# A change to a kernel

A Trainium2 kernel in Tile. Each change is traced through the code before it is run; then its result is given, and at the end why.

## The inputs

From the reference program:

~~~python
D_MODEL = 1024
BATCH = 1
SEQ = 1024
DEPTH = 2
CTX_LEN = 256
GRID_W = 64
BLOCK = 128
WINDOW = 128
ROPE_BASE = 10000.0
EPS = 1e-6
N_MOD = 6
D_FF = 4 * D_MODEL
A_HEADS = 4
A_HEAD_DIM = D_MODEL // 8
A_WIDTH = A_HEADS * A_HEAD_DIM
A_GATES = 4 * A_HEADS
B_HEADS = 8
B_KV_HEADS = 2
B_HEAD_DIM = D_MODEL // 16
B_WIDTH = B_HEADS * B_HEAD_DIM
B_KV_WIDTH = B_KV_HEADS * B_HEAD_DIM
AB_IN = 4 * A_WIDTH + A_GATES + B_WIDTH + 2 * B_KV_WIDTH
AB_OUT = A_WIDTH + B_WIDTH
C_HEADS = 8
C_KV_HEADS = 2
C_HEAD_DIM = D_MODEL // 8
C_WIDTH = C_HEADS * C_HEAD_DIM
C_KV_WIDTH = C_KV_HEADS * C_HEAD_DIM
C_IN = C_WIDTH + 2 * C_KV_WIDTH
kernel_name = 'hybrid_mlstm_swa_axial_gqa_dit'
_drawn_inputs = setup_inputs
def setup_inputs(seed: int = 0) -> dict:
    key = jax.random.key(seed)
    ks = jax.random.split(key, 24)
    n_even = (DEPTH + 1) // 2
    n_odd = DEPTH // 2
    f32 = jnp.float32
    nrm = lambda k, shape, scale: jax.random.normal(k, shape, f32) * scale
    gain = lambda k, shape: 1.0 + 0.05 * jax.random.normal(k, shape, f32)
    gate_b = jnp.concatenate([
        nrm(ks[9], (n_even, A_HEADS), 0.1),
        jax.random.uniform(ks[10], (n_even, A_HEADS), f32, 3.0, 6.0),
        nrm(ks[11], (n_even, A_HEADS), 0.1),
        jax.random.uniform(ks[12], (n_even, A_HEADS), f32, 3.0, 6.0)], axis=-1)
    return {
        'x': nrm(ks[0], (BATCH, SEQ, D_MODEL), 1.0),
        'c': nrm(ks[1], (BATCH, D_MODEL), 1.0),
        'ctx': nrm(ks[2], (BATCH, CTX_LEN, D_MODEL), 1.0),
        'c_ctx': nrm(ks[3], (D_MODEL,), 1.0),
        'ada_w': nrm(ks[4], (DEPTH, D_MODEL, N_MOD * D_MODEL), 0.5 * D_MODEL ** -0.5),
        'ada_b': nrm(ks[5], (DEPTH, N_MOD * D_MODEL), 0.02),
        'norm1_g': gain(ks[6], (DEPTH, D_MODEL)),
        'norm2_g': gain(ks[7], (DEPTH, D_MODEL)),
        'ab_w_in': nrm(ks[8], (n_even, D_MODEL, AB_IN), D_MODEL ** -0.5),
        'ab_gate_b': gate_b,
        'mlstm_norm_g': gain(ks[13], (n_even, A_WIDTH)),
        'swa_q_norm_g': gain(ks[14], (n_even, B_HEAD_DIM)),
        'swa_k_norm_g': gain(ks[15], (n_even, B_HEAD_DIM)),
        'swa_sink': nrm(ks[16], (n_even, B_HEADS), 0.5),
        'ab_w_out': nrm(ks[17], (n_even, AB_OUT, D_MODEL), AB_OUT ** -0.5),
        'c_w_in': nrm(ks[18], (n_odd, D_MODEL, C_IN), D_MODEL ** -0.5),
        'c_q_norm_g': gain(ks[19], (n_odd, C_HEAD_DIM)),
        'c_k_norm_g': gain(ks[20], (n_odd, C_HEAD_DIM)),
        'c_w_out': nrm(ks[21], (n_odd, C_WIDTH, D_MODEL), C_WIDTH ** -0.5),
        'mlp_w1': nrm(ks[22], (DEPTH, D_MODEL, D_FF), D_MODEL ** -0.5),
        'mlp_w2': nrm(ks[23], (DEPTH, D_FF, D_MODEL), D_FF ** -0.5),
    }
def setup_inputs(seed=0):
    import zlib
    import numpy as np
    out = dict(_drawn_inputs(seed))
    spreads = {}
    factors = {'norm1_g': 3.507,
     'mlstm_norm_g': 8.0,
     'swa_q_norm_g': 8.0,
     'swa_k_norm_g': 8.0,
     'swa_sink': 8.0,
     'c_q_norm_g': 8.0,
     'c_k_norm_g': 8.0}
    for name, (base, spread) in spreads.items():
        noise = np.random.default_rng([zlib.crc32(name.encode()), seed]).standard_normal(out[name].shape)
        drawn = base * np.exp(spread * noise) if base else spread * noise
        out[name] = __import__('jax').numpy.asarray(drawn.astype(out[name].dtype))
    for name, factor in factors.items():
        out[name] = (out[name] * factor).astype(out[name].dtype)
    return out
~~~

## The kernel

This version passes the check below. Parts that the changes do not touch are left out, as marked.

~~~python
from collections import deque
from itertools import chain
from contextlib import ExitStack, nullcontext
from types import SimpleNamespace
import concourse.bass as bass
import concourse.tile as tile
from concourse import mybir
from concourse._compat import with_exitstack
F32 = mybir.dt.float32
F32R = mybir.dt.float32r
BF16 = mybir.dt.bfloat16
AF = mybir.ActivationFunctionType
# ... lines 13 to 15 left out
DRAM = bass.MemoryType.DRAM
P = 128
D = 1024
ND = D // P
CTX = 256
LAT = 1024
T = CTX + LAT
NT = T // P
# ... lines 24 to 26 left out
LGS = [(256, 512, 0), (768, 512, 0)]
NFF = 4 * D // P
V_C = 0
V_AB = V_C + 16
V_N1 = V_AB + 96
# ... lines 32 to 57 left out
PG = 1024
H = PG // 2
NF = 8592
class Area:
    def __init__(self, big=None, base=0, end=None):
        self.big, self.at, self.end, self.tags = big, base, end, {}
    def place(self, tag, aps):
        self.tags[tag] = [list(aps), 0]
    def tile(self, shape, dtype, tag, name=None, bufs=1):
        n = 1
        for k in shape[1:]:
            n *= k
        if tag not in self.tags:
            self.place(tag, cuts(self.big, n, *(self.at + i * n for i in range(bufs))))
            self.at += n * bufs
            assert self.end is None or self.at <= self.end, (tag, self.at)
        t = self.tags[tag]
        ap = t[0][t[1] % len(t[0])][: shape[0], :n]
        t[1] += 1
        if len(shape) > 2:
            names = [f"d{i}" for i in range(len(shape) - 1)]
            ap = ap.rearrange(
                f"p ({' '.join(names)}) -> p {' '.join(names)}", **dict(zip(names[:-1], shape[1:-1]))
            )
        return ap
def cuts(big, n, *offs):
    return [big[:, o : o + n] for o in offs]
# ... lines 85 to 87 left out
    def tile(self, tag, name=None, shape=(P, 512)):
        b, i = self.tags[tag]
        self.tags[tag][1] += 1
        b = b[i % len(b)]
        return self.big[: shape[0], b * 512 : b * 512 + shape[1]]
class Kernel:
    def __init__(self, ctx, tc, a, out):
        self.ctx, self.tc, self.nc, self.a, self.out = ctx, tc, tc.nc, a, out
    def pool(self, ctx, name, **kw):
        kw.setdefault("bufs", 1)
        return ctx.enter_context(self.tc.tile_pool(name=name, reuse_waits="tile", **kw))
    def area(self, base, end=None):
        return Area(self.F, base, end)
    def banks(self, **tags):
        return Banks(self.psum, **tags)
    def arena(self):
        self.F = self.pool(self.ctx, "fp").tile([P, NF], F32, tag="F", name="F")
        self.px = self.pool(self.ctx, "px")
        self.ph = self.pool(self.ctx, "ph")
        wp = self.pool(self.ctx, "pw")
# ... lines 108 to 120 left out
    def consts(self):
# ... lines 122 to 129 left out
        self.asel2 = cp.tile([P, 2], F32, tag="asel2", name="asel2")
        nc.vector.tensor_tensor(self.asel2, self.asel[:, 0:2], self.asel[:, 2:4], op=ALU.add)
        self.ones = cp.tile([P, P], F32, tag="ones", name="ones")
        nc.vector.memset(self.ones, 1.0)
# ... lines 134 to 138 left out
        for name, v in (("eps", EPS), ("zero", 0.0), ("one", 1.0), ("q64", -0.5 * 4.1588830833596715), ("q128", -0.5 * 4.852030263919617)):
            t = cp.tile([P, 1], F32, tag="k" + name, name="k" + name)
            nc.vector.memset(t, v)
            self.kc[name] = t
        self.mod = [cp.tile([P, 48, 2], F32, tag=f"mod{l}", name=f"mod{l}") for l in range(2)]
        self.gs = {}
# ... lines 145 to 228 stand in the diff
        t = self.cp.tile([P, ND, 2], F32, tag=f"gs{layer}{which}", name=f"gs{layer}{which}")
        g = self.v((V_N1 if which == 1 else V_N2) + 8 * layer, 8)
        m = self.mod[layer][:, (i + 1) * 8 : (i + 2) * 8, :]
        for vv in range(1 if (layer, which) == (1, 2) else 2):
            nc.vector.scalar_tensor_tensor(t[:, :, vv], m[:, :, vv], 1.0, g, op0=ALU.add, op1=ALU.mult)
        self.gs[layer, which] = t
    def silu_c(self):
# ... lines 236 to 241 left out
        self.cs = cp.tile([P, ND, 32], F32, tag="cs", name="cs")
        nc.gpsimd.memset(self.cs, 0.0)
        nc.vector.tensor_tensor(
            self.cs[:, :, 0:2], c.rearrange("p (k v) -> p k v", v=2), e.rearrange("p (k v) -> p k v", v=2), op=ALU.mult
# ... lines 246 to 254 left out
    def norm_stats(self, g, tp, psp, pstag):
        nc = self.nc
        t0, n, vv = g
        acc = []
        for j in range(ND):
            s = tp.tile([P, 512], F32, tag="nt", name="nsq", bufs=self.nt_bufs)
            nc.scalar.activation(s[:, :n], self.x[j][:, t0 : t0 + n], AF.Square)
            eng = nc.gpsimd if j in (1, 5) else nc.vector
            while len(acc) > 1 - j % 2 and acc and (j % 2):
                eng.tensor_tensor(s[:, :n], s[:, :n], acc.pop()[:, :n], op=ALU.add)
                eng = nc.vector
            acc.append(s)
        return self.norm_rms(g, tp, psp.tile(pstag, "nps"), acc[0])
    def sum_steps(self, g, tp, ps, dst=None):
# ... lines 269 to 280 left out
    def keep_first(self, g, rs, layer, j, parts=True):
# ... lines 282 to 297 left out
    def norm_apply(self, g, rs, layer, which, tp, chunks=range(ND), three=True):
# ... lines 299 to 302 left out
    def apply_first(self, g, rs, layer, which, tp, j, three=True):
# ... lines 304 to 307 left out
        nc.vector.scalar_tensor_tensor(
            t, self.x[j][:, t0 : t0 + n], self.gs[layer, which][:, j, vv : vv + 1], rs[:, :n],
# ... lines 310 to 315 left out
    def apply_second(self, g, layer, which, j, t, three=True):
# ... lines 317 to 319 left out
        lo = self.hlo[:, j, t0 : t0 + n]
        if j % 2 and three:
            nc.gpsimd.tensor_tensor(lo, t, h.bitcast(F32), op=ALU.subtract)
        else:
            sh = self.shift_of(g, layer, which, j)
            nc.vector.scalar_tensor_tensor(lo, t, sh, h.bitcast(F32), op0=ALU.add, op1=ALU.subtract)
# ... lines 326 to 332 stand in the diff
        w.place("whi", [self.W[i][:, :PG] for i in slots])
        w.place("wlo", [self.W[i][:, PG:] for i in slots])
        return w
    def unit(self, wp, src, n=1024, eng=None, place=None):
        nc = self.nc
        if place:
            raw, hi, lo = place
        else:
            raw, hi, lo = (wp.tile([P, 1024], F32, tag=x) for x in ("raw", "whi", "wlo"))
        nc.sync.dma_start(raw[:, :n], src)
        self.split(hi[:, :n], lo[:, :n], raw[:, :n], eng or nc.gpsimd)
        return hi, lo
    def mm3(self, ps, pairs):
        nc = self.nc
        n = len(pairs)
        for i, ((sh, sl), (mh, ml)) in enumerate(pairs):
# ... lines 349 to 351 left out
    def proj(self, psp, tag, w, t0, n):
        hi, lo = w
        ps = psp.tile(tag, "pj")
# ... lines 355 to 405 left out
    def qk_norm(self, ps, t0, n, vv, tabs, g, hd, qscale, tp, ss):
        nc = self.nc
        st = self.qk_first(ps, t0, n, None if vv else tabs, hd, tp)
# ... lines 409 to 420 left out
    def mlp(self, layer, groups, save, begin, slots, filler=None, after=None):
        dr = self.pool(self.ctx, f"hd{layer}", space=DRAM)
        tile = lambda tag, n: [dr.tile([P, n], F32, tag=f"{tag}{layer}_{b}", name=f"{tag}{layer}_{b}") for b in range(NFF // 2)]
        hd = tile("hd", 9 * H), tile("hc", 2 * CTX) if len(groups) > 2 else None
        tp, queue = Area(), deque()
# ... lines 426 to 428 left out
    def mlp_hidden(self, layer, groups, hds, begin, slots, tp, feed, filler):
        nc, a = self.nc, self.a
        F, W = self.F, self.W
        ctx = groups[2:]
        c0, c1 = (slice(t0, t0 + n) for t0, n, _ in LGS)
        psp = self.banks(A=(0, 1, 2, 3, 4, 5), N=(7, 6) if ctx else (6, 7))
        parts = [W[i][:, o : o + PG] for i in slots[:5] for o in (PG, 0)]
        hd, hc = hds
        tp.place("raw", cuts(F, PG, 0, PG, 2 * PG))
        tp.place("op", parts)
# ... lines 439 to 446 stand in the diff
        x = self.x
        nat = lambda j, c: (self.hhi[:, j, c], self.hlo[:, j, c])
        J = range(4)
        B11, B21, B22, T3 = [nat(j, c0) for j in J], [nat(j + 4, c0) for j in J], [nat(j + 4, c1) for j in J], [nat(j, c1) for j in J]
        T1 = [(self.hid_places[j], self.hid_places[j + 4]) for j in J]
        T2, T4 = [], []
        def op(src):
            o = tp.tile([P, PG], F32R, tag="op")
            o = o[:, :H], o[:, H:]
            self.split(*o, src, nc.gpsimd)
            return o
        def raws(b):
            r = []
            for f in range(2):
                t = tp.tile([P, PG], F32, tag="raw")
# ... lines 462 to 464 left out
        def sums(b, A, w):
# ... lines 466 to 489 left out
        def prod(ps, w, B, first=True, last=True):
# ... lines 491 to 496 left out
        def bank(n=512):
            return psp.tile("A", "m1")[:, :n]
        def temp(n=512):
            return tp.tile([P, n], F32, tag="u")
        def finish(src, u, dst=None):
# ... lines 502 to 507 left out
        def direct(f, w, g, tag="uc", later=None):
            t0, n, _ = g
# ... lines 510 to 530 left out
        def row_sums(b, h11, h12, h22, eng=nc.vector):
# ... lines 532 to 564 left out
        def start():
# ... lines 566 to 568 left out
            todo = deque((b, x) for b in range(2) for x in r[b][2 * (1 - b) :])
# ... lines 570 to 580 left out
            S, held, k, drains = {}, deque(), [], deque()
            def one_left(n):
                while len(drains) > n:
                    drains.popleft()()
# ... lines 585 to 594 left out
            with self.tc.manual_schedule(engines={E.PE, E.DVE, E.Activation, E.Pool}):
# ... lines 596 to 606 left out
                for b in range(2):
                    for f in range(2):
# ... lines 609 to 614 left out
                        k.append(tp.tile([P, H], F32, tag="kept"))
# ... lines 616 to 624 left out
                steps = sums(2, S, R[2])
                turns = iter((4, 6, 1, 1) if ctx else (1, 1, 1, 1))
                for b in range(2):
                    for f in range(2):
# ... lines 629 to 633 left out
                        if held:
                            first_done()
                        one_left(int(not ctx))
                        drains.append(lambda ps=ps, b=b, f=f: second_done(ps, b, f))
                        one_left(int(bool(ctx)))
                        beside(next(turns))
                        if ctx and (b, f) in ((0, 1), (1, 0)):
                            next(steps)
                        elif not ctx and (b, f) == (0, 0):
                            next(steps)
                            next(steps)
                        elif not ctx and b:
                            for _ in range((4, 2)[f]):
                                next(steps)
                for g in ctx:
                    for f in range(4):
                        direct(f, A[f // 2][2 * (f % 2) : 2 * (f % 2) + 2], g, "kept", drains)
                        one_left(int(f < 3))
                        beside(1)
                        next(steps)
                one_left(0)
# ... lines 655 to 661 stand in the diff
                tp.place("raw", cuts(F, PG, 0, PG, 2 * PG, 6 * PG))
            for _ in steps:
                pass
            return S
        def pair(b, A, nxt):
            f0, f1 = 2 * b, 2 * b + 1
            def step():
                next(nxt, None)
            def fill(k):
                if filler and b > k:
                    next(filler(fp, psp, "N"), None)
            ps, t = bank(), temp()
            prod(ps, A["11"], B11)
            nc.scalar.activation(t, ps, AF.Copy)
# ... lines 676 to 735 left out
        def ahead():
# ... lines 737 to 741 left out
            eng = nc.gpsimd
# ... lines 743 to 762 left out
        def load(b):
            if b < NFF // 2 and b not in R:
                R[b] = raws(b)
        A = start()
# ... lines 767 to 769 left out
        for b in range(2, NFF // 2):
            B = {}
# ... lines 772 to 785 left out
    def mlp_feed(self, layer, hds, tp, queue):
# ... lines 787 to 789 left out
        L, R = slice(0, H), slice(H, PG)
        nb = NFF // 2
        kinds = ("14", "56", "27", "3", "C") if hc else ("14", "3", "27", "56")
        steps = [(k, b) for k in kinds for b in range({"3": nb // 2, "C": NFF}.get(k, nb))]
        ready = {}
        def load(t, src, behind=False):
            t = t if len(src.shape) == 2 else t.rearrange("p (k n) -> p k n", k=src.shape[1])
            with self.tc.issue_after(fd.mark.ins) if behind and hc else nullcontext():
                nc.sync.dma_start(t, src)
        def load_a(k):
# ... lines 800 to 804 left out
            w = [tp.tile([P, PG], F32, tag="raw")]
# ... lines 806 to 813 left out
            else:
                e = int(kind == "27")
                w.append(tp.tile([P, PG], F32, tag="raw")[:, :H])
# ... lines 817 to 822 left out
                t = None if b % 2 else tp.tile([P, H], F32, tag="bc")
# ... lines 824 to 834 left out
        def split_a(k, eng):
            kind, b = steps[k]
            w = ready.pop((k, "a"))
            x = w[0]
            tt = lambda o, p, q, how: eng.tensor_tensor(o, p, q, op=how)
            if kind == "14":
                tt(x[:, L], x[:, L], x[:, R], ALU.add)
            elif kind == "56":
                tt(x[:, R], x[:, R], x[:, L], ALU.subtract)
                tt(x[:, L], x[:, L], w[1], ALU.add)
            elif kind == "27":
                tt(x[:, L], x[:, L], x[:, R], ALU.subtract)
                tt(x[:, R], w[1], x[:, R], ALU.add)
            o = ready[k, "A"] = [tp.tile([P, PG], F32R, tag="op") for _ in "hl"]
            self.split(*o, x, eng)
        def split_b(k, eng):
            t = ready.pop((k, "b"))
            kind, b = steps[k]
            if kind == "C":
                if b % 2 == 0:
                    o = tp.tile([P, PG], F32R, tag="oc")
                    ready["oc"] = o[:, :H], o[:, H:]
                    self.split(*ready["oc"], t, nc.gpsimd)
# ... lines 858 to 864 stand in the diff
            load_a(k)
            load_b(k)
        def more():
            k = fd.next
            if k == len(steps):
                return
            while fd.at < len(steps):
                kind = steps[fd.at][0]
                if fd.at > k + (4 if not hc or kind in ("14", "56", "27") else 1 if "3" in (kind, steps[k][0]) else 2):
# ... lines 874 to 880 stand in the diff
            free = [self.ph.tile([P, ND * T], F32, tag=t, name=t + "raw") for t in ("hhi", "hlo")]
            tp.place("raw", cuts(free[0], PG, *(i * PG for i in range(10))))
            tp.place("b", cuts(free[1], PG, *(i * PG for i in range(6))))
            tp.place("y", cuts(free[1], H, *(6 * PG + i * H for i in range(8))))
        fd.load, fd.more, fd.prepare, fd.at, fd.next = load_both, more, prepare, 3, 3
        return fd
    def mlp_out(self, layer, groups, save, slots, tp, feed, queue, after):
        nc = self.nc
        F = self.F
        nb = NFF // 2
        bank = lambda i: self.psum[:, i * 512 : i * 512 + 512]
        psp = self.banks(A=(4, 1, 3))
        L, R = slice(0, H), slice(H, PG)
        c0, c1 = (slice(t0, t0 + n) for t0, n, _ in LGS)
        gates = self.mod[layer][:, 40:48, :]
        minus = F[:, 8 * PG + CTX : 8 * PG + CTX + ND]
        nc.vector.tensor_scalar(minus, gates[:, :, 0], -1.0, None, op0=ALU.mult)
# ... lines 898 to 914 left out
        def drain(base, uses, direct, now, done):
# ... lines 916 to 936 left out
        to = {
            1: ((*C11, 1), (*C22, 1)), 2: ((*C21, 1), (*C22, -1)), 3: ((*C12, 1), (*C22, 1)),
            4: ((*C11, 1), (*C21, 1)), 5: ((*C11, -1), (*C12, 1)), 6: ((*C22, 1),), 7: ((*C11, 1),),
        }
        plan = {"14": ((1, L, 0), (4, R, 4)), "56": ((5, L, 0), (6, R, 4)), "27": ((2, R, 0), (7, L, 4)), "3": ((3, L, 0), (3, R, 0))}
        if after:
            order, done = ("14", "56", "27", "3"), {}
        else:
            order, done = ("14", "3", "27", "56"), {2: (C21,), 5: (C11, C12), 6: (C22,)}
        side = None
        for stage, kind in enumerate(order):
            ns = nb // 2 if kind == "3" else nb
            final = stage == 3
            for b in range(ns):
# ... lines 951 to 956 left out
                elif not (final and not after and b == ns - 1):
                    A, B = queue.popleft()
                    if final and not after and b == ns - 2:
                        two = [(A, B), queue.popleft()]
# ... lines 961 to 963 left out
                for m, half, base, e, A, B in work:
# ... lines 965 to 968 left out
                    if last:
                        now = (C11, C21) if after and kind == "27" else ()
                        drain(base, to[m], final, now, done.get(m, ()))
# ... lines 972 to 988 left out
        for _ in side:
# ... lines 990 to 993 left out
        for f in range(NFF):
            A, B = queue.popleft()
# ... lines 996 to 1023 left out
    def norm_steps(self, g, layer, which, tp, ps, dst=None, gap=1, three=True):
        for s in self.sum_steps(g, tp, ps, dst):
            yield
        for _ in range(gap):
# ... lines 1028 to 1045 left out
    def gates(self, kp, cbt, psp, dr, gd):
        nc = self.nc
        ta, tb = self.slot(0, F32), self.slot(1, F32R)
# ... lines 1049 to 1052 left out
        mr = kp.tile([P, T], F32R, tag="mr", name="mr")
        ir = kp.tile([P, T], F32R, tag="ir", name="ir")
# ... lines 1055 to 1059 left out
        for i in range(4):
            R = (FW, BW)[i % 2]
# ... lines 1062 to 1094 left out
        heads = lambda x: x[:, 0:80].rearrange("p (h c) -> p h c", c=NT)
# ... lines 1096 to 1105 left out
        c0 = col[:, 2:3]
        nc.vector.tensor_tensor(row, row, self.ident, op=ALU.mult)
        nc.vector.tensor_reduce(c0, row, AX.X, ALU.add)
        nc.vector.scalar_tensor_tensor(m, b, c0, m, op0=ALU.add, op1=ALU.max)
# ... lines 1110 to 1129 left out
        cb = cbt.tile([P, 2, 4, NT], F32, tag="cb")
        tq = cbt.tile([P, 2, NT, 12], F32, tag="tq")
        ps = across(4)
        for d in range(2):
            nc.vector.tensor_copy(cb[:, d], ps[:, 64 * d : 64 * d + 40].rearrange("p (h c) -> p h c", h=4))
        ps = psp.tile("G", "tqps")
# ... lines 1136 to 1141 left out
    def mixer0(self):
        nc, a = self.nc, self.a
        cp = self.cp
        dr = self.pool(self.ctx, "dr0", space=DRAM)
        mixd = [dr.tile([P, T], F32, tag=f"m0_{k}", name=f"m0_{k}") for k in range(ND)]
        ud = [[dr.tile([P, T], F32, tag=f"u{h}{i}", name=f"u{h}{i}") for i in range(4)] for h in range(4)]
# ... lines 1148 to 1150 left out
        with ExitStack() as ctx:
            kp = self.pool(ctx, "kp", side="right")
            with ExitStack() as c2:
                sp = self.sp = self.pool(c2, "sp")
                small = Area(sp.tile([P, 640], F32, tag="small", name="small"))
                wp = self.weights_ring((0, 1), (0, PG))
                psp = self.banks(A=(0, 1), B=(2, 3), Q=(4,), S=(5,), G=(4,))
                tp = self.area(6 * PG, 8 * PG)
                tb = self.area(5 * PG + H, 6 * PG)
                gd = dr.tile([4, 4, T], F32, tag="gd", name="gd")
                tr = self.F[:, 8 * PG : 8 * PG + 2 * P].rearrange("p (d q) -> p d q", d=2)
                E = mybir.EngineType
                with self.tc.manual_schedule(engines={E.PE, E.DVE, E.Activation, E.Pool, E.SP}):
                    st, qs, uw = self.front(sp, kp, small, ud, gd)
                    nc.sync.dma_start(tr, a["tri"].rearrange("d p q -> p d q"))
# ... lines 1166 to 1171 stand in the diff
                self.gps = self.banks(A=(5, 6, 7))
                heads = [self.gather(wp, tb, ud, h, 0 if h else 5, {1: uw}) for h in range(4)]
                for _ in range(2):
                    next(heads[0])
                nc.vector.tensor_copy(idb, self.ident)
                selc = small.tile([P, 1], F32, tag="selc")
                for d in range(2):
                    for h in range(4):
                        k = d * 4 + h
                        r = 64 * d + h
                        nc.vector.tensor_tensor(
                            selc, self.ident[:, r : r + 1], self.ident[:, r + 32 : r + 33], op=ALU.add
                        )
# ... lines 1185 to 1191 stand in the diff
                    k = keep.tile(list(t.shape), F32, tag=f"k{len(kept)}")
                    nc.vector.tensor_copy(k, t)
                    kept.append(k)
            self.stage_weights()
            self.mlstm(mr, ir, *kept, tri, idb, sel, mixd, ud)
        hb = self.hb = self.pool(self.ctx, "hb", side="right").tile([P, 5 * H], F32R, tag="hb", name="hb")
        self.hid = Area()
        self.hid_places = cuts(self.hidA, H, 0, H, 2 * H) + cuts(hb, H, *(i * H for i in range(5)))
# ... lines 1200 to 1202 left out
        return self.out_proj0(mixd)
    def stage_weights(self):
        wp = self.pool(self.ctx, "pw2")
        self.W += [wp.tile([P, 2 * PG], F32R, tag=f"W{i}", name=f"W{i}") for i in range(2, 6)]
        self.hidA = wp.tile([P, 3 * H], F32R, tag="hidA", name="hidA")
    def front(self, sp, kp, small, ud, gd):
        nc, a, F, W = self.nc, self.a, self.F, self.W
        self.nrs_bufs, self.nt_bufs = 3, 5
        groups = dict(zip("ABC", TGS))
        x = self.x
        sl = [sp.tile([P, T], F32, tag=f"s{i}", name=f"s{i}f") for i in range(7)]
        ring = [t[:, :PG].rearrange("p (e n) -> p e n", e=2) for t in sl]
        own = [kp.tile([P, T], F32R, tag=t, name=t + "v")[:, :PG] for t in ("mr", "ir")]
        gs = self.gs[0, 1] = self.cp.tile([P, ND, 2], F32, tag="gs01", name="gs01")
        bank = lambda b: self.psum[:, b * 512 : b * 512 + 512]
        V, K = dict(zip("ABC", map(bank, (0, 1, 2)))), dict(zip("ABC", map(bank, (3, 5, 6))))
        mod = bank(7)
# ... lines 1220 to 1228 left out
        acc = F[:, 6 * PG : 6 * PG + H]
        temps = [F[:, 5 * PG + H : 6 * PG], F[:, 6 * PG + H : 7 * PG], small.big[:, P : P + H]]
        scaled, begun, left = {}, set(), {}
        tabs = F[:, :PG], F[:, PG : 2 * PG]
        places = {"A": CTX, "B": CTX + H, "C": 0}
        heads = {}
# ... lines 1235 to 1239 left out
        sums = {**dict(zip(("kA", "kB", "kC"), map(bank, (7, 4, 0)))), **dict(zip(("qC", "qA", "qB"), map(bank, (4, 0, 1))))}
        query = dict(zip("CAB", map(bank, (5, 6, 7))))
        unit = {"A": bank(2), "B": bank(3)}
        first = {"A": bank(4), "B": bank(1), "C": bank(2)}
        KH, KL, VV, qs = [], [], [], []
# ... lines 1245 to 1482 left out
        def query_low(gh):
            s, n, vv = cut(gh[0])
            h = int(gh[1])
            src, hi = heads[gh[0]]["t"][64 * h : 64 * h + 64, :], qs[h][64 * h : 64 * h + 64, s]
# ... lines 1487 to 1492 left out
        steps = {
# ... lines 1494 to 1513 left out
        def queries(psp, pr, qs):
            w = self.unit(self.wp0, a["win0"][U_QB + pr])
            qs += [self.slot(2 * (pr % 2) + h, F32R) for h in range(2)]
            for g in TGS:
# ... lines 1518 to 1520 left out
                s = slice(t0, t0 + n)
                for h in range(2):
                    src = t[64 * h : 64 * h + 64, :n]
                    hi = qs[h][64 * h : 64 * h + 64, s]
                    nc.scalar.activation(hi, src, AF.Copy)
                    nc.gpsimd.tensor_tensor(qs[h][64 - 64 * h : 128 - 64 * h, s], src, hi.bitcast(F32), op=ALU.subtract)
                yield
        return (KH, KL, VV, queries), qs, weights["U"][2:]
    def gather(self, wp, tb, ud, h, done=0, ready={}):
        nc, a = self.nc, self.a
        for i in range(done // 3, 4):
            w = ready.get(i) if done and i in ready else self.unit(wp, a["win0"][U_M + 4 * h + i])
            for t0, n, vv in TGS[done - 3 * i if 3 * i < done else 0 :]:
                ps = self.proj(self.gps, "A", w, t0, n)
                e = tb.tile([P, 512], F32, tag="ev")
                if i == 1:
                    nc.scalar.activation(e[:, :n], ps[:, :n], AF.Copy, scale=float(P) ** -0.5)
                elif i == 3:
                    nc.scalar.activation(e[:, :n], ps[:, :n], AF.Exp, scale=-1.0)
                else:
# ... lines 1541 to 1547 stand in the diff
        mixt = self.slot(6, F32)
        pts = [self.slot(7, F32R), sp.tile([P, T], F32R, tag="s6", name="ptl")]
        def scores(pr, qs, blk):
            kv = pr // 2
            ws = psp.tile("S", "sw", (P, 1536)).rearrange("p (b n) -> p b n", b=3)
# ... lines 1553 to 1556 left out
            nm = small.tile([P, 6, 2], F32, tag="nm", bufs=4)
            for h in range(2):
                q = qs[h][:, q0 : q0 + P]
                o = ws[:, 2, h * CTX : h * CTX + CTX]
                nc.tensor.matmul(o, q, KH[kv][:, 0:CTX], start=True, stop=False)
                nc.tensor.matmul(o, q, KL[kv][:, 0:CTX], start=False, stop=True)
# ... lines 1563 to 1592 left out
        def values(pr, blk, sc, chunks, mix):
            kv = pr // 2
            nk = len(chunks)
            pt = [x.rearrange("p (k q) -> p k q", q=256) for x in pts]
            for k0 in range(0, nk, 2):
                n = min(2, nk - k0)
                ps = psp.tile("B", "pT")
                for i in range(n):
                    for h in range(2):
                        o = i * 256 + h * P
                        nc.tensor.transpose(ps[:, o : o + P], sc[:, h, (k0 + i) * P : (k0 + i + 1) * P], self.ident)
                src = ps[:, : n * 256].rearrange("p (k q) -> p k q", q=256)
                self.split(pt[0][:, k0 : k0 + n, :], pt[1][:, k0 : k0 + n, :], src, nc.vector)
            ps = psp.tile("B", "o")
            for i, c in enumerate(chunks):
                v = VV[c // 5][:, c % 5, kv, :]
                nc.tensor.matmul(ps[:, :256], v, pt[0][:, i, :], start=i == 0, stop=False)
                nc.tensor.matmul(ps[:, :256], v, pt[1][:, i, :], start=False, stop=i == nk - 1)
# ... lines 1611 to 1617 stand in the diff
        def finish(pr, blk, sc, chunks, mix):
# ... lines 1619 to 1639 stand in the diff
            if pr == 3:
                tb.place("ev", cuts(self.F, H, 5 * PG, 0, H))
# ... lines 1642 to 1649 stand in the diff
                while done < total * (pr * NT + blk + 1) // (4 * NT):
                    done += 1
                    if done % 2 or next(fill, 0) == 0:
                        next(rest, None)
            for _ in fill:
                pass
            qs = nxt
        for _ in rest:
            pass
        finish(*pend)
        for g in gates:
            pass
        return g
    def mlstm(self, mr, ir, cb, tq, tri, idb, sel, mixd, ud):
        nc, a = self.nc, self.a
        GR = ((2, 4), (6, 4), (0, 2))
        E = P + 1
        order = [list(range(NT)), [1, 0] + list(range(NT - 1, 1, -1))]
        wp = self.weights_ring((0, 1, 2, 3), (0, PG, 2 * PG))
        scr, scr2 = (self.ph.tile([P, ND * T], F32, tag=x, name=x + "s") for x in ("hhi", "hlo"))
# ... lines 1670 to 1681 left out
        tp = self.area(3 * PG, NF - 320)
        psp = self.banks(A=(0, 1), T=(2,), S=(3,), W=(4,), C=(5,), N=(6, 7))
        kts.append(tp.tile([P, NT, P], F32, tag="kt", name="kt"))
# ... lines 1685 to 1687 left out
            ps = psp.tile("T", "ml_t")
# ... lines 1689 to 1720 left out
        def outputs(h, q, k, gi):
            C, vt = Cs[h % 2], vts[h % 2]
            c0, n = GR[gi]
# ... lines 1724 to 1783 left out
            ps = psp.tile("T", "hT")
# ... lines 1785 to 1811 left out
                    ps = psp.tile("A", "wo")
# ... lines 1813 to 1821 left out
        st = states(0)
        qk = next(st)
        fill = window_out()
# ... lines 1825 to 1827 left out
        for _ in range(NT - 1):
# ... lines 1829 to 1840 left out
        psp.tags.update(self.banks(W=(4, 1)).tags)
# ... lines 1842 to 1849 left out
    def out_tile(self, psp, w, mv, i, g, late=False):
        t0, n, vv = g
        ps = psp.tile("A", "op")
        for k in range(4):
            self.out_mm(ps[:, :n], w[k], i, mv[k], k == 0, k == 3)
        done = lambda: self.residual(0, 16, i, t0, n, vv, ps)
# ... lines 1856 to 1863 left out
        a, wp = self.a, self.weights_ring((4, 5, 0, 1), (PG, 2 * PG, 0, 0))
# ... lines 1865 to 1870 left out
    def mixer1(self, xd, side):
        nc, a = self.nc, self.a
        NH, NKV, QT = 8, 2, 256
        dr = self.pool(self.ctx, "dr1", space=DRAM)
        mixd = [dr.tile([P, LAT], F32, tag=f"m1_{h}", name=f"m1_{h}") for h in range(NH)]
        psp = self.banks(A=(0, 5, 6, 7, 1, 2), Q=(3, 4))
        wk, wv = self.wk, self.wv
        KL = [[self.hid_places[4 * s + 2 * kv : 4 * s + 2 * kv + 2] for kv in range(NKV)] for s in range(2)]
# ... lines 1879 to 1889 left out
        kp = [self.area(3 * PG + 5 * H * kv, 3 * PG + 5 * H * (kv + 1)) for kv in range(NKV)]
# ... lines 1891 to 1920 left out
                ps = psp.tile("A", "vps")
# ... lines 1922 to 1935 left out
        for _ in range(ND):
# ... lines 1937 to 1941 left out
        for _ in side:
# ... lines 1943 to 1961 left out
        wp = self.weights_ring((4, 5), (0,))
# ... lines 1963 to 1972 left out
        sp = self.area(NF - 16, NF)
        qs, units = {}, {}
# ... lines 1975 to 1984 left out
            A = psp.tile("A", "pj")
# ... lines 1986 to 2040 left out
            u.acc = aw.tile([P, QT], F32, tag="acc")
# ... lines 2042 to 2090 left out
        def split_mix(t0, j, m, eng=nc.vector):
            self.split(self.hhi[:, j, t0 : t0 + 512], self.hlo[:, j, t0 : t0 + 512], m, eng)
        raw = [self.F[:, i * PG : i * PG + PG] for i in (0, 0, 1, 0)]
# ... lines 2094 to 2096 left out
        heads = {}
# ... lines 2098 to 2151 left out
        psp = self.banks(A=(0,), O=(1,), S=(3, 4, 5, 6, 7))
        ACC, S = (self.psum[:, b * 512 : e * 512] for b, e in ((2, 3), (3, 8)))
        us = {}
        fill = iter(())
# ... lines 2156 to 2199 left out
        wp = self.weights_ring((0, 1, 2, 3, 5, 4), (2 * PG, 0, PG))
        psp = self.banks(A=(1, 2, 0), B=(7, 6))
# ... lines 2202 to 2210 left out
        for g in LGS:
# ... lines 2212 to 2218 left out
            sums = self.sum_steps(g, self.nt, rs, (self.save, 0))
# ... lines 2220 to 2233 left out
    def out_proj0(self, mixd):
        nc, a = self.nc, self.a
        psp = self.banks(A=range(6), B=(7, 6))
# ... lines 2237 to 2247 left out
        for (t0, n, vv), place in zip(TGS[1:], places):
            mv[t0] = []
            for k in range(4):
                m = mp.tile([P, 512], F32, tag="mixr", bufs=4)
                nc.sync.dma_start(m[:, :n], mixd[k][:, t0 : t0 + n])
                mv[t0].append([x[:, :n] for x in place[2 * k : 2 * k + 2]])
                self.split(*mv[t0][k], m[:, :n], nc.gpsimd)
        c1, ctx = TGS[1:]
        rs = psp.tile("B", "nps")
        sums = self.sum_steps(c1, self.nt, rs, (self.save, 0))
        for i in range(ND):
            self.out_tile(psp, self.wout, mv[c1[0]], i, c1)
            s = next(sums)
        done = []
        tile = lambda i: done.append(self.out_tile(psp, self.wout, mv[ctx[0]], i, ctx, late=True))
        return SimpleNamespace(
            rs=rs, rms=lambda: self.norm_rms(c1, None, rs, s),
            tiles=[(lambda i=i: tile(i), lambda i=i: done[i]()) for i in range(ND)],
            ctx=self.norm_steps(ctx, 0, 2, self.nt, self.psum[:, 7 * 512 :], (self.save, 0), 0),
        )
def pack(inp):
    import numpy as np
    f = {k: np.asarray(v) for k, v in inp.items()}
    a = {}
    a["x"] = np.ascontiguousarray(
# ... lines 2273 to 2279 stand in the diff
    two = lambda g: np.concatenate([g, g])
    gb = np.zeros(P, np.float32)
    gbi = f["ab_gate_b"][0]
    for i, grp in enumerate((0, 2, 1, 3)):
# ... lines 2284 to 2286 left out
    vec = [
        np.stack([cols(f["c"][0]), cols(f["c_ctx"])], -1).reshape(P, 16),
# ... lines 2289 to 2292 left out
        cols(two(sqg)), cols(two(swp(sqg))), cols(two(skg)), cols(two(swp(skg))),
        cols(cqg), cols(swp(cqg)), cols(ckg), cols(swp(ckg)),
        np.broadcast_to(f["swa_sink"][0][None, :], (P, 8)),
        gb[:, None],
    ]
    a["vec"] = np.ascontiguousarray(np.concatenate(vec, 1))
    assert a["vec"].shape == (P, NV) and a["vec"].dtype == np.float32
# ... lines 2300 to 2338 left out
    r = np.arange(P)
    a["asel"] = np.stack([(r % 64 == 32 * u + v) for u in range(2) for v in range(2)], 1).astype(np.float32)
    a["ident"] = np.eye(P, dtype=np.float32)
    return a
@with_exitstack
def body(ctx: ExitStack, tc: tile.TileContext, a, out):
# ... lines 2345 to 2350 left out
    dr = k.pool(ctx, "dr", space=DRAM)
    xd = dr.tile([P, ND, LAT], F32, tag="xd", name="xd")
    saves = [dr.tile([P, ND, T], F32, tag=f"xs{l}", name=f"xs{l}") for l in range(2)]
    k.save = saves[0]
    k.open_x()
    nt = k.area(5 * PG, NF)
    k.nt = nt
    begin = k.mixer0()
# ... lines 2359 to 2367 stand in the diff
        if g == TGS[0]:
            for which in (1, 2):
                k.make_gs(1, which)
        return k.norm_steps(g, 1, 1, nt, psp.tile("A", "nps"), None if vv else (xd, CTX), gap, g != TGS[1])
# ... lines 2372 to 2376 left out
def kernel(**inputs):
    import numpy as np
    import concourse.bacc as bacc
    from concourse.bass_utils import run_bass_kernel_spmd
# ... lines 2381 to 2383 left out
    for name, v in packed.items():
        arrays[f"in_{name}"] = v
        a[name] = nc.dram_tensor(f"in_{name}", v.shape, mybir.dt.from_np(v.dtype), kind="ExternalInput").ap()
# ... lines 2387 to 2392 left out
~~~

## The check

Each version is built for the chip and then run in the instruction-level simulator with its race detector on. The run must end, and the outputs must be finite and agree with the reference within bounds. A version can fail by a data race, a semaphore race, a deadlock, NaN or inf, wrong values, a read of memory that it has not written, or a refusal by the build. The simulator fills memory that was never written with NaN and refuses most reads of bytes that still belong to an earlier tile. Tile gives a tile its slot at its first write; tiles of one tag take their slots in the order in which the code first writes them, while other ready work may be reordered; a deadlock over slots is found when the kernel is built.

## Change 1, to the kernel above

~~~diff
--- before.py
+++ after.py
@@ -145,84 +145,53 @@
         nc.scalar.preload_act_table_set("natural_log_exp_and_others")
     def v(self, i, n=1):
         return self.vec[:, i : i + n]
-    def ada_sums(self, layer, block, streams, tp, psp, tag, sums=None, marks=(3, 7), behind=None):
-        nc, a = self.nc, self.a
-        if sums:
-            acc = [[t] for t in sums]
-        else:
-            sums = [psp.tile(t, "adacc") for t in "XY"[:streams]]
-            acc = [[tp.tile([P, n], F32, tag=f"acc{v}") for _ in range(512 // n)] for v, n in enumerate((512, 256)[:streams])]
-        for k in range(ND):
-            w = tp.tile([P, 512], F32, tag="raw")
-            with self.tc.issue_after(behind.ins) if behind else nullcontext():
-                nc.sync.dma_start(w, a["ada_w"][layer, k * P : (k + 1) * P, block * 512 : block * 512 + 512])
-            for v in range(streams):
-                c = self.cs[:, k, v : v + 1]
-                if k == 0:
-                    nc.vector.tensor_scalar(sums[v], w, c, None, op0=ALU.mult)
-                elif k < ND - 1:
-                    nc.vector.scalar_tensor_tensor(sums[v], w, c, sums[v], op0=ALU.mult, op1=ALU.add)
-                else:
-                    n = 512 // len(acc[v])
-                    for i, t in enumerate(acc[v]):
-                        x = slice(i * n, i * n + n)
-                        nc.vector.scalar_tensor_tensor(t, w[:, x], c, sums[v][:, x], op0=ALU.mult, op1=ALU.add)
-            if k in marks:
+    def ada_load(self, w, layer, c, k0):
+        o = (c - 16) * P if layer == 0 else (32 + c) * P
+        n = w.shape[1]
+        self.nc.sync.dma_start(w, self.a["ada_t"][o : o + P, k0 : k0 + n])
+    def ada_sum(self, layer, c, v, w, cond, first, out):
+        m = self.mod[layer][:, c, v : v + 1]
+        init = self.v(V_AB + layer * 48 + c) if first else m
+        self.nc.vector.tensor_tensor_reduce(out, w, cond, 1.0, init, op0=ALU.mult, op1=ALU.add, accum_out=m)
+    def ada_rows(self, tiles, conds, ring, out, pace):
+        load = lambda lc: (*lc, w := ring.tile([P, PG], F32, tag="raw"), self.ada_load(w, *lc, 0))
+        todo = iter(tiles)
+        held = deque(load(lc) for _, lc in zip(range(2), todo))
+        yield
+        while held:
+            layer, c, w, _ = held.popleft()
+            for v, cond in enumerate(conds):
+                for h in (slice(0, H), slice(H, PG)):
+                    with pace():
+                        self.ada_sum(layer, c, v, w[:, h], cond[:, h], h.start == 0, out)
+                    yield
+            held += [load(lc) for _, lc in zip(range(1), todo)]
+    def ada_late(self, crow, two, one, ring, banks, out):
+        nc = self.nc
+        def fill(bank, v, h):
+            t = ring.tile([P, H], F32, tag="raw")
+            nc.sync.dma_start(t, crow[v : v + 1, h * H : h * H + H].to_broadcast([P, H]))
+            nc.scalar.activation(bank, t, AF.Copy)
+        def load(layer, c, h):
+            w = ring.tile([P, H], F32, tag="raw")
+            self.ada_load(w, layer, c, h * H)
+            return w
+        for h in range(2):
+            for v in range(2):
+                fill(banks[v], v, h)
+            for n, lc in enumerate(two):
+                w = load(*lc, h)
+                for v in range(2):
+                    self.ada_sum(*lc, v, w, banks[v], h == 0, out)
+                if n % 3 == 2:
+                    yield
+        fill(banks[0], 0, 0)
+        fill(banks[1], 0, 1)
+        for n, lc in enumerate(one):
+            for h in range(2):
+                self.ada_sum(*lc, 0, load(*lc, h), banks[h], h == 0, out)
+            if n % 2:
                 yield
-        pt = psp.tile(tag, "adapt")
-        for v in range(streams):
-            n = 4 // len(acc[v])
-            for i in range(4):
-                o = 8 * v + 2 * i
-                t = acc[v][i // n][:, i % n * P : i % n * P + P]
-                nc.tensor.matmul(pt[:, o : o + 2], t, self.ones[:, 0:2], start=True, stop=True)
-        c0 = block * 4
-        for v in range(streams):
-            nc.vector.tensor_tensor(
-                self.mod[layer][:, c0 : c0 + 4, v], pt[:, 8 * v : 8 * v + 8].rearrange("p (i e) -> p i e", e=2)[:, :, 0],
-                self.v(V_AB + layer * 48 + c0, 4), op=ALU.add,
-            )
-    def ada_pieces(self, pieces, *args, behind=None, **kw):
-        for layer, block, streams, marks in pieces:
-            yield from self.ada_sums(layer, block, streams, *args, marks=marks, behind=behind, **kw)
-            behind = None
-        yield
-    def ada_quarter(self, q, tp, psp):
-        nc, a = self.nc, self.a
-        acc = tp.tile([P, 512], F32, tag="adaacc")
-        for kk in range(2):
-            ps = psp.tile("D", "adaps")
-            for e in range(2):
-                w = tp.tile([P, 2, 2, 256], F32, tag="raw")
-                k0 = 4 * kk + 2 * e
-                src = a["ada_w"][0, k0 * P : (k0 + 2) * P, 0:2048].rearrange("(k p) (b n) -> p k b n", p=P, b=2)
-                for b in range(2):
-                    nc.sync.dma_start(w[:, :, b, :], src[:, :, b, q * 256 : q * 256 + 256])
-                for i in range(2):
-                    c = 2 * e + i
-                    nc.tensor.matmul(
-                        ps[32 * c : 32 * c + 32, :], self.cs[:, k0 + i, :], w[:, i, :, :].rearrange("p b n -> p (b n)"),
-                        start=True, stop=True, tile_position=(0, 32 * c),
-                    )
-            if kk == 0:
-                nc.scalar.activation(acc, ps, AF.Copy)
-            else:
-                nc.vector.tensor_tensor(acc, ps, acc, op=ALU.add)
-        pt = psp.tile("D", "adapt")
-        for i in range(4):
-            nc.tensor.matmul(pt[:, 2 * i : 2 * i + 2], acc[:, i * P : (i + 1) * P], self.asel2, start=True, stop=True)
-        j = slice(2 * q, 2 * q + 2)
-        bc = lambda t: t.unsqueeze(2).to_broadcast([P, 2, 2])
-        ab = self.v(V_AB, 16).rearrange("p (b i) -> p b i", b=2)[:, :, j]
-        nc.vector.tensor_tensor(
-            self.mod[0][:, :16, :].rearrange("p (b i) v -> p b i v", b=2)[:, :, j, :],
-            pt[:, :8].rearrange("p (b i v) -> p b i v", b=2, v=2),
-            ab.unsqueeze(3).to_broadcast([P, 2, 2, 2]), op=ALU.add,
-        )
-        nc.vector.scalar_tensor_tensor(
-            self.gs[0, 1][:, j, :], self.mod[0][:, 8 + 2 * q : 10 + 2 * q, :], 1.0, bc(self.v(V_N1 + 2 * q, 2)),
-            op0=ALU.add, op1=ALU.mult,
-        )
     def make_gs(self, layer, which):
         nc = self.nc
         i = 0 if which == 1 else 3
@@ -326,7 +295,7 @@
     def split(self, hi, lo, src, eng):
         nc = self.nc
         nc.scalar.activation(hi, src, AF.Copy)
-        eng.tensor_tensor(lo, src, hi.bitcast(F32), op=ALU.subtract)
+        return eng.tensor_tensor(lo, src, hi.bitcast(F32), op=ALU.subtract)
     def weights_ring(self, slots, raws):
         w = self.wr = Area()
         w.place("raw", cuts(self.F, PG, *raws))
@@ -439,8 +408,7 @@
         tp.place("s", cuts(F, H, 5 * PG))
         kept, rest = (cuts(F, H, *(o + i * H for i in range(n))) for o, n in ((3 * PG, 4), (7 * PG, 2)))
         fp = Area()
-        fp.place("raw", cuts(F, H, 5 * PG + H, 6 * PG) + (rest[1:] if ctx else []))
-        fp.place("acc0", cuts(F, H, 6 * PG + H))
+        fp.place("raw", cuts(F, H, 5 * PG + H, 6 * PG, 6 * PG + H) + (rest[1:] if ctx else []))
         tp.place("kept", kept)
         tp.place("u", rest)
         tp.place("uc", cuts(F, CTX, 8 * PG))
@@ -655,7 +623,6 @@
                 beside(99)
             spare = [self.slot(i, F32) for i in (3, 7)]
             tp.place("u", kept + rest[: 1 if ctx else 2] + [c for t in spare for c in cuts(t, H, 0, H)])
-            fp.place("acc1", [t[:, PG : PG + CTX] for t in spare])
             psp.tags["A"] = [[4, 5, 6, 0, 1, 2, 3] if ctx else list(range(8)), 0]
             psp.tags["N"] = [[7], 0]
             if not ctx:
@@ -858,7 +825,7 @@
                 o = [x[:, b % 2 * CTX : b % 2 * CTX + CTX] for x in ready["oc"]]
             else:
                 o = [tp.tile([P, PG], F32R, tag="op") for _ in "hl"]
-                self.split(*o, t, eng)
+                fd.behind = self.split(*o, t, eng)
             queue.append((ready.pop((k, "A")), o))
         fd = SimpleNamespace(load_a=load_a, load_b=load_b, split_a=split_a, split_b=split_b)
         def load_both(k):
@@ -874,7 +841,8 @@
                     break
                 load_both(fd.at)
                 fd.at += 1
-            split_a(k, nc.vector)
+            with self.tc.issue_after(fd.behind.ins):
+                split_a(k, nc.vector)
             split_b(k, nc.vector)
             fd.next = k + 1
         def prepare():
@@ -1166,6 +1134,13 @@
                     nc.vector.tensor_copy(tri, tr)
                     band = self.area(8 * PG, NF).tile([P, 3 * P], F32, tag="band")
                     nc.sync.dma_start(band, a["band"])
+                self.crow = dr.tile([2, D], F32, tag="crow", name="crow")
+                with self.tc.issue_after(self.fronted.ins):
+                    for v in range(2):
+                        nc.sync.dma_start(self.crow[v].rearrange("(k p) -> p k", p=P), self.cs[:, :, v])
+                    conds = [kp.tile([P, T], F32, tag=t, name=t + "c")[:, :PG] for t in ("mr", "ir")]
+                    for v, t in enumerate(conds):
+                        nc.sync.dma_start(t, self.crow[v : v + 1, :].to_broadcast([P, D]))
                 self.wp0, self.tp0, self.qt_bufs = wp, tp, 1
                 wp.place("raw", cuts(self.F, PG, 2 * PG))
                 tb.place("ev", cuts(self.F, H, 5 * PG))
@@ -1185,7 +1160,7 @@
                         for i in range(2):
                             nc.vector.tensor_scalar(sel[:, i, k : k + 1], selc, (-1.0, 1.0)[i], None, op0=ALU.mult)
                 self.gps = psp
-                mr, ir, cb, tq = self.swa(sp, small, tb, psp, wp, mixd, heads, st, qs, band, self.gates(kp, small, psp, dr, gd))
+                mr, ir, cb, tq = self.swa(sp, small, tb, psp, wp, mixd, heads, st, qs, band, conds, self.gates(kp, small, psp, dr, gd))
                 keep = self.area(NF - 320)
                 kept = []
                 for t in (cb, tq):
@@ -1541,7 +1516,7 @@
                     nc.scalar.activation(e[:, :n], ps[:, :n], AF.Copy)
                 nc.sync.dma_start(ud[h][i][:, t0 : t0 + n], e[:, :n])
                 yield
-    def swa(self, sp, small, tb, psp, wp, mixd, heads, st, qs, band, gates):
+    def swa(self, sp, small, tb, psp, wp, mixd, heads, st, qs, band, conds, gates):
         nc, a = self.nc, self.a
         KH, KL, VV, queries = st
         scs = [self.slot(4 + i, F32).rearrange("p (h n) -> p h n", h=2) for i in range(2)]
@@ -1611,7 +1586,7 @@
             ob = small.tile([P, 256], F32, tag="ob")
             nc.scalar.activation(ob[0:64], ps[64:128, :256], AF.Copy)
             for h in range(2):
-                nc.vector.tensor_tensor(
+                paced[0] = nc.vector.tensor_tensor(
                     mix[64 * h : 64 * h + 64, blk * P : blk * P + P],
                     ps[0:64, h * P : h * P + P], ob[0:64, h * P : h * P + P], op=ALU.add,
                 )
@@ -1619,21 +1594,15 @@
             values(pr, blk, sc, chunks, mix)
             if blk == NT - 1:
                 nc.sync.dma_start(mixd[4 + pr], mix)
-        def rest():
-            F = self.F
-            sums = [tb.tile([P, 512], F32, tag="adaacc"), F[:, 4 * PG + H : 5 * PG]]
-            ad = Area()
-            ad.place("raw", cuts(F, H, 3 * PG, 3 * PG + H, 4 * PG))
-            ada = self.ada_pieces([(0, b, 2, (1, 3, 5, 7)) for b in range(4, 10)], ad, psp, "A", sums=sums, behind=self.fronted)
-            for i, s in enumerate(s for h in heads for s in h):
-                yield
-                if i % 5 in (0, 2, 3):
-                    next(ada, None)
-                    yield
-            yield from ada
+        ring = Area()
+        ring.place("raw", cuts(self.F, PG, 3 * PG, 4 * PG))
+        ada = self.ada_rows(
+            [(0, c) for c in range(16, 40)], conds, ring, self.F[:, 5 * PG + H : 6 * PG], lambda: self.tc.issue_after(paced[0].ins)
+        )
+        rest = chain(*heads)
+        paced = [self.fronted]
         pend = g = None
-        rest = rest()
-        total, done, left = 3 * 3 + 48 - 7 + 25, 0, 0
+        total, done, left = 3 * 3 + 48 - 7, 0, 0
         for pr in range(4):
             nxt = []
             fill = queries(psp, pr + 1, nxt) if pr < 3 else iter(())
@@ -1642,8 +1611,12 @@
             mix = mixt
             for blk in range(NT):
                 s = scores(pr, qs, blk)
+                for _ in range(2):
+                    next(ada, None)
                 if pend:
                     finish(*pend)
+                for _ in range(2):
+                    next(ada, None)
                 if pr == 3:
                     g = next(gates, g)
                 pend = (pr, blk, *s, mix)
@@ -2273,7 +2246,9 @@
         np.concatenate([f["ctx"][0], f["x"][0]], 0).T.reshape(ND, P, T).transpose(1, 0, 2)
     )
     cols = lambda v: np.asarray(v).reshape(-1, P).T
-    a["ada_w"] = f["ada_w"]
+    w = f["ada_w"]
+    a["ada_w"] = np.ascontiguousarray(w[:1, :, :2048])
+    a["ada_t"] = np.ascontiguousarray(np.concatenate([w[0, :, 2048:].T, w[1].T]))
     swp = lambda g: np.roll(g, len(g) // 2)
     cqg, ckg = f["c_q_norm_g"][0], f["c_k_norm_g"][0]
     sqg, skg = f["swa_q_norm_g"][0], f["swa_k_norm_g"][0]
@@ -2359,9 +2334,9 @@
     steps = []
     def filler(tp, psp, tag):
         if not steps:
-            pieces = [(0, b, 2, (2, 5, 7)) for b in (10, 11)]
-            pieces += [(1, b, 2, (2, 5, 7)) if b < 4 else (1, b, 1, (3, 7)) for b in range(12)]
-            steps.append(k.ada_pieces(pieces, tp, psp, tag))
+            two = [(0, c) for c in range(40, 48)] + [(1, c) for c in range(16)]
+            banks = [psp.tile(t, "adac") for t in "XY"]
+            steps.append(k.ada_late(k.crow, two, [(1, c) for c in range(16, 48)], tp, banks, psp.tile(tag, "adao")))
         return steps[0]
     def to_mixer1(g, psp, gap):
         t0, n, vv = g
~~~

### Trace

1. The hunks in order:
- `ada_load`, `ada_sum`, `ada_rows` and `ada_late` replace the sums along k, the matmuls by `ones` and the quarter routine.
- `split` returns its subtract.
- `fp` "raw" gains F[6PG+H:7PG]; "acc0" and "acc1" go.
- `split_b` stores `fd.behind`, and `split_a` runs under `issue_after(fd.behind.ins)`.
- mixer0 adds the DRAM tile `crow` [2,1024] and two `conds` on kp tags "mr"/"ir".
- `swa` takes `conds`, stores `paced[0]`, and makes four `next(ada)` calls per block. `rest` becomes a plain chain, and total loses 25.
- `pack` cuts `ada_w` to layer 0, columns 0:2048, and adds `ada_t` (4096+6144 rows by 1024).
- The filler becomes one `ada_late` with PSUM tags X, Y and N.

2. Do the rows of `ada_t` match the chunks? Layer 0, c=16 gives o=0, which is column 2048 of w[0]; c=47 gives 31*128, ending at 4096. Layer 1, c=0 gives 32*128=4096, and c=47 gives 79*128, ending at 10240, the last row. Partition p holds column c*128+p over k, so a free-dim dot product with the condition is mod[p, c]. The bias is `self.v(V_AB + layer*48 + c)`, the index the removed code used. The values agree.

3. Is the order of k right? `crow[v].rearrange("(k p) -> p k", p=P)` takes cs[p,k,v] to position k*128+p. `cols` packs c as reshape(-1,P).T, so cs[p,k] is element k*128+p. v=0 is c and v=1 is c_ctx, and mod's last axis uses the same convention. The DMA has 4-byte runs, about 1024 descriptors, far under 65,535 per engine: slow but legal by count. The Trainium skill states that a DMA reading an earlier DMA's result needs that DMA's semaphore. `crow` is a pool tile, so Tile records write then read and supplies the wait. The broadcast repeats only a source.

4. Could the kp tags deadlock? "mr" holds first `own`, then `conds`, then `mr` from `gates`. `ada_rows` yields once after the loads, then 24*2*2=96 times: 97 calls. Four calls a block finish them in the 25th block (pr=2, blk=4). `gates` is a generator, first advanced at `if pr == 3`, block 31. All reads of conds are therefore traced before the first write of mr.

5. The other end: may `own` still be read after conds is written? `own` is PG=1024 wide, whereas V needs 5*2*128=1280 per tile, so it cannot be VV. It may hold `uw`, read by heads[0]'s first step, traced just after the conds DMAs; the deciding lines are left out. In that case the conds DMA waits for own's release. The matmul reading uw needs nothing from conds, and the block stands outside `manual_schedule`, so that work can go first. The printed lines form no cycle.

6. `ada_rows` by hand. The first call loads c=16 to F[3PG:4PG] and c=17 to F[4PG:5PG]. Calls 2 to 5 do v=0 low, v=0 high, v=1 low, v=1 high on c=16. Then the 6th call loads c=18 into the first place, after the last read of c=16. `zip(range(2), todo)` tests the range first and drops no item. The last trips find todo empty, and held drains. The old raws and sums covered the same 3PG..5PG. The scratch F[5PG+H:6PG] was old "adaacc", which filled that whole area, so no other tag lives there.

7. Is `ada_sum` legal? First half: init is the bias column; second half: init is m, also `accum_out`. That is a same-engine read after write with an accumulator, which the Trainium skill calls unsafe without a semaphore; Tile tracks m as scalar operand and as output and adds it. In `ada_late` the inputs are w (SBUF) and one PSUM bank, within the limit of one PSUM tensor input, and the PSUM output is fp32. All operands start at partition 0. The builder's exact signature is not printed.

8. `paced` is assigned before the first `next(ada)`; `values` only sets an item, so the closure works. Edges run from later to earlier instructions. Initially it is `self.fronted`, whose edge binds only on its own engine. `total` is 9+48-7=50: three queries of 3, and gathers 48-5-2=41. Loops after the pacing drain fill and rest anyway.

9. Is `fd.behind` set before `more`? `fd.next` starts at 3, so steps 0 to 2 go through `split_b` earlier, and they are kind "14", which takes the else branch. Those calls are left out, but without them the first queue entries would not exist. Stage "C" keeps the last value. Again the edges point backwards.

10. `ada_late` count. Two halves of 24 chunks, a yield every 3: 16. Then 32 chunks, a yield every 2: 16. All work ends by call 32. The old pieces had 6*3+8*2=34 yields before the final matmuls, so 35 calls. Fewer are needed now. mod[0][40:48] completes in call 11, later than before, yet its printed use is at the start of `mlp_out`. Layer 1 from c=16 gets v=0 only, as the old one-stream blocks did, and `make_gs(1, 2)` reads only vv=0.

11. The banks are held for longer. `out` is an N tile; at the end of `start`, `psp.tags["N"] = [[7], 0]` while A with ctx is 4,5,6,0,1,2,3, so A does not rotate over bank 7. X and Y were already held across yields as running sums. Where their tags are placed is left out. The old code took them anew per piece and the new code once, which matters only if an unseen line moves them. Refilling banks X and Y by ScalarE after VectorE's reads is a write after read in one psum tensor, which Tile orders. The skill's bank-collision rule is met by that same serialisation.

12. `fp` "raw": 5PG+H, 6PG, 6PG+H and, with ctx, 7PG+H. "u" keeps rest[:1], which is 7PG, so these two do not overlap. The not-ctx raw at 6PG belongs to the other layer, and body's printed filler packs layer 0's tail.

13. No concrete fault came out. The riskiest new access is the reuse of "mr"/"ir" by conds, closed by `if pr == 3:` guarding `next(gates, g)` after 97 of 160 calls. What remains is the builder's acceptance of the reduce with a pointer init, and the unseen X/Y placement. The forecast is that the version passes.

Verdict before the run: it passes the check (chance of passing: 77 in 100).

### Result

The version passed the check.

## Why change 1 passed

A near version read memory that it had not written, or went out of bounds:

~~~text
RuntimeError: Attempt to read data for sbuf tensor mod0_82 (id: 17) accessed memory that's partially uninitialized
~~~

From that version to this one:

~~~diff
--- before.py
+++ after.py
@@ -157,5 +157,5 @@
         load = lambda lc: (*lc, w := ring.tile([P, PG], F32, tag="raw"), self.ada_load(w, *lc, 0))
         todo = iter(tiles)
-        held = deque(load(lc) for lc, _ in zip(todo, range(2)))
+        held = deque(load(lc) for _, lc in zip(range(2), todo))
         yield
         while held:
@@ -166,5 +166,5 @@
                         self.ada_sum(layer, c, v, w[:, h], cond[:, h], h.start == 0, out)
                     yield
-            held += [load(lc) for lc, _ in zip(todo, range(1))]
+            held += [load(lc) for _, lc in zip(range(1), todo)]
     def ada_late(self, crow, two, one, ring, banks, out):
         nc = self.nc
~~~

The place where this could most easily break is the two-deep prefetch in `ada_rows`. It must load every chunk in `for c in range(16, 40)`, since an omitted column of mod0 is written by nothing else printed. The lines that keep it right are `held = deque(load(lc) for _, lc in zip(range(2), todo))` and `held += [load(lc) for _, lc in zip(range(1), todo)]`. `zip` asks its arguments in order, so an exhausted range ends it before `todo` is touched: 16 and 17, then 18, then 19, up to 39, which is 24 chunks.

The near version put `todo` first. There `zip` takes a chunk, finds the range empty and discards the chunk. The first fill loses 18; each refill keeps one and loses the next, so 19, 21, up to 39 are kept and the even chunks 18 to 38, 11 in all, are lost. Their columns of `self.mod[0]` stay unwritten, and the message names mod0 as "partially uninitialized". The message does not name the reader; likely it is the first reader of a lost column, such as `make_gs`. The rule is Python's `zip` order in the code; the simulator's check exposed it.

On a chip. No chip run of this version is shown, and a pass in the simulator leaves that open.

The trace in hindsight. The forecast was right. Step 6 decided it: it tested that `zip(range(2), todo)` "drops no item" and that the last trips drain; the first of these is exactly what the near version got wrong. Its counts hold on recounting: 97 calls end in block 25, `total` is 50, and `ada_late` takes 32 calls. Steps 5, 9, 11 and 12 rested partly on left-out lines: readers of `own`, the early `split_b` calls, the X and Y tags, and the filler's use without ctx or before the end of `start`, where "u" still holds all of `rest`, 7PG+H included. For the simulator, the result settles the doubts of step 13, the reduce with a pointer init and the X/Y placement, and shows no cycle over "mr"/"ir". Step 13 ranked the kp reuse as the riskiest access; the near version's failure shows that the prefetch coverage was at least as delicate.

To carry over. When a change feeds a generator's prefetch from a shared iterator through `zip` with a range, check which argument comes first, and list the items for the first fill, one refill and the last, against the columns that later code reads.
